# A change to a kernel

A Trainium2 kernel in raw Bass. Each change is traced through the code before it is run; then its result is given, and at the end why.

## The inputs

From the reference program:

~~~python
D_MODEL = 1024
BATCH = 1
SEQ = 512
DEPTH = 2
N_A_LAYERS = DEPTH // 2
N_B_LAYERS = DEPTH - N_A_LAYERS
FOX_HEADS = 16
FOX_HEAD_DIM = D_MODEL // FOX_HEADS
FOX_WIDTH = FOX_HEADS * FOX_HEAD_DIM
FOX_IN_COLS = 3 * FOX_WIDTH + FOX_HEADS
MLA_HEADS = 8
QK_NOPE_DIM = 128
QK_ROPE_DIM = 64
V_HEAD_DIM = 128
Q_LORA_RANK = 384
KV_LORA_RANK = 256
ROPE_BASE = 10000.0
D_FF = 4 * D_MODEL
Q_BLOCK = 128
EPS = 1e-6
DEPTH_2 = 1
N_BRANCH = 4
MIX = D_MODEL // 4
ML_HEADS = 4
ML_DH = MIX // ML_HEADS
ML_CHUNK = 64
GLA_HEADS = 4
GLA_DH = MIX // GLA_HEADS
GLA_RANK = 16
GLA_TAU = 16.0
GLA_CHUNK = 16
CONF_WIDTH = 31
SC_WIDTH = 3
FFN_WIDTH = 3
FFN_HIDDEN = ((8 * D_MODEL // 3 + 255) // 256) * 256
IN_WIDTH = sum(w for _, w in IN_SPLITS)
_drawn_inputs = setup_inputs
def setup_inputs(seed=0):
    out = dict(first_inputs(seed))
    for name, value in second_inputs(seed + 1).items():
        if name != "x":
            out[name + "_2"] = value
    return out
def setup_inputs(seed=0):
    import zlib
    import numpy as np
    out = dict(_drawn_inputs(seed))
    spreads = {}
    factors = {'norm_mix_g': 3.139,
     'kv_norm_g': 8.0,
     'mla_kv_a_norm_g': 7.94,
     'mla_q_a_norm_g': 8.0,
     'tm_post_g_2': 3.706,
     'cm_pre_g_2': 2.943,
     'cm_post_g_2': 4.022,
     'ml_i_bias_2': 64.0,
     'ml_f_bias_2': 51.592,
     'ml_norm_g_2': 8.0,
     'gla_a_bias_2': 6.506,
     'gla_norm_g_2': 8.0,
     'conf_dw_b_2': 8.0,
     'conf_ln_g_2': 8.0,
     'conf_ln_b_2': 44.5,
     'conf_out_b_2': 30.17,
     'merge_gate_b_2': 8.0}
    for name, (base, spread) in spreads.items():
        noise = np.random.default_rng([zlib.crc32(name.encode()), seed]).standard_normal(out[name].shape)
        drawn = base * np.exp(spread * noise) if base else spread * noise
        out[name] = __import__('jax').numpy.asarray(drawn.astype(out[name].dtype))
    for name, factor in factors.items():
        out[name] = (out[name] * factor).astype(out[name].dtype)
    return out
~~~

## The kernel

This version passes the check below. Parts that the changes do not touch are left out, as marked.

~~~python
from contextlib import ExitStack
import numpy as np
import concourse.bass as bass
from concourse import mybir
F32 = mybir.dt.float32
F32R = mybir.dt.float32r
BF16 = mybir.dt.bfloat16
I32 = mybir.dt.int32
ACT = mybir.ActivationFunctionType
ALU = mybir.AluOpType
AX_X = mybir.AxisListType.X
P = 128
T = 512
D = 1024
KT = D // P
PANEL = KT * P
QB = T // P
EPS = 1e-6
BIG = 1e30
FOX_HEADS = 16
# ... lines 21 to 29 left out
QKT = Q_RANK // P
# ... lines 31 to 36 left out
HEADS = 4
DH = MIX // HEADS
# ... lines 39 to 45 left out
HID = ((8 * D // 3 + 255) // 256) * 256
HID_T = HID // P
BRANCHES = 4
F_ROW, I_ROW, A_ROW = 0, 32, 64
MIX_T = MIX // P
CONF = 2
SC = CONF + 2 * MIX_T
ML = SC + 3 * MIX_T
GLA = ML + 4 * MIX_T
# ... lines 55 to 60 left out
PANEL0, at = {}, 0
for _name, _n in RUNS:
# ... lines 63 to 68 stand in the diff
FF_ORDER = (("u", 0), ("u", 1), ("d", 0), ("u", 2), ("d", 1), ("u", 3), ("d", 2), ("d", 3))
# ... lines 70 to 78 left out
VEC, at = {}, 0
for _name, _n in VEC_COLS:
    VEC[_name] = at
    at += _n
N_VEC = at
def panels(w):
    k, n = w.shape
    return w.reshape(k // P, P, n // P, P).transpose(2, 1, 0, 3).reshape(-1)
# ... lines 87 to 89 left out
def lay_out(i):
# ... lines 91 to 95 left out
        for part in range(3):
# ... lines 97 to 100 left out
        up, down = f["ffn_w_up"][layer], f["ffn_w_down"][layer]
# ... lines 102 to 107 left out
    s.append(panels(np.concatenate([w, swapped], axis=1)))
# ... lines 109 to 119 left out
    at = 8 * MIX + 2 * HEADS
# ... lines 121 to 124 left out
    narrow = np.zeros((D, P), np.float32)
    narrow[:, F_ROW:F_ROW + HEADS], narrow[:, I_ROW:I_ROW + HEADS] = w_if[:, HEADS:], w_if[:, :HEADS]
    narrow[:, A_ROW:A_ROW + GLA_RANK] = w_a
    for half in range(2):
        s.append(one_panel(narrow[half * D // 2:(half + 1) * D // 2]))
    gla = np.concatenate([gla[:, 3 * MIX:], gla[:, :3 * MIX]], axis=1)
    for part in (conf, sc, ml, gla):
# ... lines 132 to 136 left out
    for j in range(KT):
        cols = slice(j * P, (j + 1) * P)
        if j + 1 < KT:
# ... lines 140 to 151 stand in the diff
            s.append(panels(down[first[c] * P:first[c + 1] * P]))
# ... lines 153 to 200 left out
        self.sem, self.count, self.moved = sem, 0, 0
# ... lines 202 to 212 left out
def program(nc, d, out, crow):
    with ExitStack() as ctx:
        def sb(name, shape, dt=F32):
            return ctx.enter_context(nc.sbuf_tensor(name, shape, dt))
        def sem(name):
            return ctx.enter_context(nc.semaphore(name))
        x = sb("x", [P, KT, T])
        b_hi = [sb(f"b_hi{i}", [P, KT, T], F32R) for i in range(3)]
        with nc.sbuf_tensor("early", [P, KT, T], F32) as early:
            pass
        b_lo = [sb(f"b_lo{i}", [P, KT, T], F32R) for i in (2, 0, 1)]
        b_lo = [b_lo[1], b_lo[2], b_lo[0]]
        w_raw = [sb(f"w_raw{i}", [P, PANEL]) for i in range(2)]
        w_hi = [sb(f"w_hi{i}", [P, PANEL], F32R) for i in range(2)]
        w_lo = [sb(f"w_lo{i}", [P, PANEL], F32R) for i in range(2)]
        vec = sb("vec", [P, N_VEC])
# ... lines 229 to 234 left out
        arena = sb("arena", [P, ARENA, T])
        last_vt = sb("last_vt", [P, 3 * DH])[:]
        bank = [ctx.enter_context(nc.psum_tensor(f"bank{i}", [P, T], F32)) for i in range(8)]
        acc = bank[0:2]
        s_bank = bank[2:5]
        t_bank = bank[5:7]
        c_bank = bank[7]
        def ar(i, n=1):
            return arena[:, i:i + n, :].rearrange("p a t -> p (a t)")
        def col(name, k=0):
            return vec[:, VEC[name] + k:VEC[name] + k + 1]
        rstd, ssum = ar(0), ar(2)
        sq = [ar(3), ar(4)]
        eps = col("eps")
# ... lines 249 to 252 left out
        ada_w = [ar(10, 2), ar(12, 2)]
# ... lines 254 to 259 stand in the diff
        ka = [[ar(10 + 2 * m + h) for h in range(2)] for m in range(2)]
# ... lines 261 to 281 left out
        sq_g, ssum_g, rstd_f = [ar(12), ar(13)], ar(14), ar(31)
        mod_t = [ar(8 + i) for i in range(4)]
        mod_y = [ar(12 + i) for i in range(4)]
# ... lines 285 to 323 left out
        y_at = 16
        sq_u, sq_x, x_u = [ar(24), ar(25)], [ar(26), ar(27)], ar(7)
        ssum_u, ssum_xu, ssum_x = ar(28), ar(29), ar(30)
        cm_mean, rstd_cm = ar(1), ar(31)
        mean_bank = t_bank + [s_bank[2]]
# ... lines 329 to 334 stand in the diff
        rmin, rsum, rinv = small[:, 0:8], small[:, 8:16], small[:, 16:24]
        P_AT = [P * i * (i + 1) // 2 for i in range(QB)]
# ... lines 337 to 345 left out
        mm_done, acc_free = sem("mm_done"), sem("acc_free")
        prep_hi, prep_lo = sem("prep_hi"), sem("prep_lo")
# ... lines 348 to 356 left out
        ada_cin, ada_silu, ada_done = sem("ada_cin"), sem("ada_silu"), sem("ada_done")
# ... lines 358 to 360 left out
        x_done = sem("x_done")
# ... lines 362 to 368 stand in the diff
# ... lines 369 to 383 left out
        gate_early, gate_done, branch_read, merge_out, merge_hi, merge_lo = (
            sem(n) for n in ("gate_early", "gate_done", "branch_read", "merge_out", "merge_hi", "merge_lo"))
# ... lines 386 to 390 left out
        TILE0, before = {}, 0
# ... lines 392 to 394 left out
        FREE0 = dict(TILE0, w_o=TILE0["mix_in"], ffn2=TILE0["mix_in"] + KT)
# ... lines 396 to 398 left out
        PREP0 = {"fox": 0, "ff_a": KT, "mla": 2 * KT, "cq": 3 * KT, "ckv": 3 * KT + QKT,
                 "ff_b": 3 * KT + KVKT + QKT}
# ... lines 401 to 407 left out
        FFN2_STEPS, first = [], 0
# ... lines 409 to 507 left out
        def _(pe):
# ... lines 509 to 518 left out
            def panel_ready(g):
                pe.wait_ge(w_lo_done, g + 1)
# ... lines 521 to 523 left out
            def tile(g, t, slot, buf, n=KT, before_k=None, free=None):
                panel_ready(g)
                bank_free(t if free is None else free)
                products(acc[slot][:], slot, n, lambda k: b_hi[buf][:, k, :],
                         lambda k: b_lo[buf][:, k, :], 0, P, before_k=before_k).then_inc(mm_done, 1)
# ... lines 529 to 541 left out
            def segment(run, first, n, buf, lead=None, before_k=None, depth=KT, begun=False):
                g0, t0, f0 = PANEL0[run] + first, TILE0[run] + first, FREE0[run] + first
                start = 1 if begun else 0
                if lead is not None or before_k is not None:
                    tile(g0, t0, 0, buf, n=depth, before_k=before_k, free=f0)
                    if lead is not None:
                        lead()
                    tile(g0 + 1, t0 + 1, 1, buf, n=depth, free=f0 + 1)
                    start = 1
                with pe.Fori(start, n // 2) as half:
                    for s in range(2):
                        tile(2 * half + (g0 + s), 2 * half + (t0 + s), s, buf, n=depth, free=2 * half + (f0 + s))
# ... lines 554 to 777 left out
            for s in range(2):
# ... lines 779 to 797 stand in the diff
                if not (isinstance(i, int) and i < 4):
# ... lines 799 to 806 stand in the diff
# ... lines 807 to 1011 left out
            with pe.Fori(2, KT // 2) as jj:
                merge_tile(2 * jj, 0)
# ... lines 1014 to 1044 stand in the diff
                    products(acc[s][:], s, KT, lambda k: b_hi[0][:, k, :], lambda k: b_lo[0][:, k, :], 0, P).then_inc(mm_done, 1)
                with pe.Fori(EARLY_W // 2 + 1, FFN2_CHUNKS[0]) as half:
                    for s in range(2):
                        tile(2 * half + (g0 + s), 2 * half + (TILE0["ffn2"] + s), s, 0, free=2 * half + (f0 + s))
# ... lines 1049 to 1059 left out
        def _(act):
            def split(half, slot, width, used, to=None):
                act.wait_ge(w_in[slot], 16 * half + 16)
                if used is not None:
                    act.wait_ge(mm_done, used)
                to = w_hi[slot][:, 0:width] if to is None else to
                nc.scalar.activation(to, w_raw[slot][:, 0:width], ACT.Copy).then_inc(w_hi_done, 1)
            def segment(run, first, n, mid, before0, before1, before2=None, fresh=0, width=PANEL, last=1):
                half0, t0 = (PANEL0[run] + first) // 2, TILE0[run] + first
                if fresh < 1:
                    split(half0, 0, width, t0 - last)
                before0()
                if fresh < 2:
                    split(half0, 1, width, t0)
                before1()
                start = 1
                if before2 is not None:
                    split(half0 + 1, 0, width, t0 + 1)
                    before2()
                    mid(0, 0)
                    mid(1, 1)
                    split(half0 + 1, 1, width, t0 + 2)
                    mid(2, 0)
                    start = 2
                else:
                    mid(0, 0)
                with act.Fori(start, n // 2) as half:
                    split(half + half0, 0, width, 2 * half + (t0 - 1))
                    mid(2 * half - 1, 1)
                    split(half + half0, 1, width, 2 * half + t0)
                    mid(2 * half, 0)
# ... lines 1091 to 1102 left out
            def x_tile(k):
                return x[:, bass.ds(k, 1), :].rearrange("p a t -> p (a t)")
# ... lines 1105 to 1110 left out
            def root(norm, dst=rstd, bias=eps):
                act.wait_ge(norm_sum, NORM[norm] + 1)
                inverse_root(dst, c_bank[:], bias, norm_rstd)
# ... lines 1114 to 1223 left out
            def ffn(run, hid, before, norm, last_mid):
                for i, (what, c) in enumerate(FF_ORDER):
# ... lines 1226 to 1238 left out
                    else:
                        segment(run, i * KT, KT, mid, lambda: before(KT - 1, 1), nothing)
                    before = mid
# ... lines 1242 to 1247 stand in the diff
                    ready_root()
            last_a = prepare_x("mla", TILE0["ff_a"] + 7 * KT, ("mix_g1", "kv_g"), ((0, 1), (0, 0)))
            before = ffn("ff_a", (1, 2), out_a, "ff_a", last_a)
# ... lines 1251 to 1300 left out
            def squares_of(norm, src, ready, count):
                def mid(j, s):
                    act.wait_ge(prep_lo, j + (PREP0[norm] - 1))
                    act.wait_ge(ready, j + (count + 1))
                    act.activation(sq[s], src(j), ACT.Square).then_inc(prep_hi, 1)
                return mid
            def y_tile(j):
# ... lines 1308 to 1333 stand in the diff
            def narrow():
                act.wait_ge(mm_done, t0 + 2)
                f, i = slice(F_ROW, F_ROW + HEADS), slice(I_ROW, I_ROW + HEADS)
                act.activation(row_z, s_bank[2][f, :], ACT.Identity, bias=col("ml_bf")[f, :])
                act.activation(row_u, s_bank[2][i, :], ACT.Identity, bias=col("ml_bi")[i, :])
                act.activation(gla_a, s_bank[2][A_ROW:A_ROW + GLA_RANK, :], ACT.Copy).then_inc(rows_in, 1)
# ... lines 1340 to 1422 left out
            beside = {15: short_high,
# ... lines 1424 to 1427 left out
# ... lines 1428 to 1438 stand in the diff
                    act.wait_ge(sc_out, 2)
                if i - 1 == GLA + 2:
# ... lines 1441 to 1515 left out
            def gate_of(j, m, b):
# ... lines 1517 to 1521 left out
                act.activation(gate_at(j, m, b), bank[:], ACT.Sigmoid,
                               bias=vec[:, bass.ds(j + (VEC["gate_b"] + b * KT), 1)]).then_inc(gate_done, 1)
            def merged_high(j, m):
# ... lines 1525 to 1530 stand in the diff
                    split(5 * jj + (half0 + i // 2), i % 2, PANEL, 8 * j + (t0 + used))
                    if p == 1:
# ... lines 1533 to 1538 stand in the diff
            merge_tile(3, 1, 1)
            with act.Fori(2, KT // 2) as jj:
                merge_tile(2 * jj, jj, 0)
# ... lines 1542 to 1579 stand in the diff
            for what, c, first in FFN2_STEPS:
                n, f0 = FFN2_CHUNKS[c], FREE0["ffn2"] + first
                hid_buf, hid0 = b_hi[1 + c % 2], HID0["ffn2"] + HID_AT[c]
                half0, t0 = (PANEL0["ffn2"] + first) // 2, TILE0["ffn2"] + first
                if what == "u":
# ... lines 1585 to 1591 left out
                    def gate_hidden(j, f0=f0, hid_j=HID_AT[c]):
                        act.wait_ge(acc_free, 2 * j + (f0 + 1))
                        act.activation(hid_a, hid_a, ACT.Silu).then_inc(hid_silu, 1)
                    def hidden_high(j, hid_j=HID_AT[c], buf=hid_buf):
                        act.wait_ge(hid_out, j + (hid_j + 1))
                        act.activation(buf[:, bass.ds(j, 1), :].rearrange("p a t -> p (a t)"), hid_v, ACT.Copy)\
# ... lines 1598 to 1606 stand in the diff
                        tap(1, 0, bank=up_bank[2:4])
                        tap(1, 1, bank=up_bank[2:4])
# ... lines 1609 to 1641 left out
        def _(dve):
            steps = Steps(dve_step)
            def own(ins):
# ... lines 1645 to 1651 stand in the diff
                def panel(half, s):
                    if not (isinstance(half, int) and half == 0 and s < fresh):
# ... lines 1654 to 1682 left out
            def x_tile(k):
                return x[:, bass.ds(k, 1), :].rearrange("p a t -> p (a t)")
# ... lines 1685 to 1699 left out
            def root_set(norm):
                dve.wait_ge(norm_rstd, NORM[norm] + 1)
# ... lines 1702 to 1831 left out
# ... lines 1832 to 1837 stand in the diff
                    def relu(j, s, t0=t0, c=c):
                        n = j + (HID0[run] + c * KT)
                        dve.wait_ge(mm_done, j + (t0 + 1))
# ... lines 1841 to 1851 left out
                    def lead1():
                        post(KT - 1, 1)
                        if i == 1:
# ... lines 1855 to 1860 stand in the diff
                        now = add_to_x(t0), last_post if c == FF_CHUNKS - 1 else nothing
                    segment(run, i * KT, KT, *now, lead0, lead1, (lambda: root_set(norm)) if i == 0 else None,
                            beside=beside if 1 <= i < 7 else None)
# ... lines 1864 to 1959 left out
            def add_squares(norm):
                def post(j, s):
                    dve.wait_ge(prep_hi, j + (PREP0[norm] + 1))
                    dve.wait_ge(prep_lo, j + PREP0[norm])
                    dve.tensor_tensor(ssum, ssum, sq[s], ALU.add).then_inc(prep_lo, 1)
# ... lines 1965 to 2007 stand in the diff
            def gate_sums():
                dve.wait_ge(row_ln, 2)
                own(dve.scalar_tensor_tensor(row_z, row_z, 0.0, row_b, ALU.min, ALU.subtract))
                own(dve.tensor_tensor_scan(row_b, row_z, row_z, 0.0, ALU.add, ALU.min))
                dve.tensor_tensor(row_u, row_u, row_b, ALU.subtract).then_inc(row_u_done, 1)
            def gate_maxima():
                dve.wait_ge(row_u_done, 1)
                own(dve.tensor_tensor_scan(row_z, row_u, row_u, 0.0, ALU.max, ALU.max))
                dve.tensor_scalar(row_z, row_z, -1.0, None, ALU.mult).then_inc(row_max, 1)
                dve.wait_ge(row_max, 1)
                dve.tensor_tensor(row_b, row_z, row_b, ALU.subtract).then_inc(row_floor, 1)
# ... lines 2019 to 2045 left out
            def finish_x(first):
                for k in (first, first + 1):
                    dve.scalar_tensor_tensor(x[:, k, :], x[:, k, :], col("final_g", k), rstd_f, ALU.mult, ALU.mult)\
                       .then_inc(x_done, 1)
# ... lines 2050 to 2104 left out
            def head_norm(i, src, root, dst, gain, gates):
# ... lines 2106 to 2108 left out
                else:
                    dve.tensor_tensor(dst, src, root, ALU.mult).then_inc(head_h, 1)
                    dve.wait_ge(head_h, i + 1)
                dve.scalar_tensor_tensor(dst, dst, gain, gates, ALU.mult, ALU.mult).then_inc(head_out, 1)
# ... lines 2113 to 2120 stand in the diff
                      21: lambda: (gates_by_key(), conf_deviations()),
# ... lines 2122 to 2127 left out
            def panels(first, last):
                for i in range(first, last):
# ... lines 2130 to 2136 stand in the diff
            dve.wait_ge(dve_step, steps.count)
            dve.sem_inc(conv_done, 2)
# ... lines 2139 to 2202 left out
            def branches(j, m):
# ... lines 2204 to 2219 left out
                dve.tensor_tensor(merged[m], merged[m], gate_at(j, m, 3), ALU.add).then_inc(merge_out, 1)
            def merged_low(j, m):
# ... lines 2222 to 2227 stand in the diff
                    split(5 * jj + (half0 + i // 2), i % 2)
                    if p == 0:
# ... lines 2230 to 2235 stand in the diff
                steps.enter(jj - 2, 4)
                merge_tile(2 * jj, jj, 0)
                merge_tile(2 * jj + 1, jj, 1)
            steps.leave(KT // 2 - 2)
# ... lines 2240 to 2245 stand in the diff
                    dve.tensor_copy(y_tile(j), acc[s][:]).then_inc(acc_free, 1)
                return evac
            def mixed_sums(j):
                s = j % 2
                def into(sums, src):
                    return dve.tensor_tensor(sums, sums, src, ALU.add) if j else dve.tensor_copy(sums, src)
# ... lines 2252 to 2279 stand in the diff
            dve.wait_ge(mix_mean, 2)
            own(dve.scalar_tensor_tensor(cm_mean, mean_bank[1][:], 2.0, cm_mean, ALU.mult, ALU.add))
            own(dve.tensor_tensor(cm_mean, cm_mean, rstd, ALU.mult))
            dve.wait_ge(mix_mean, 3)
            own(dve.tensor_tensor(cm_mean, mean_bank[2][:], cm_mean, ALU.add))
            dve.tensor_scalar(cm_mean, cm_mean, 0.0, None, ALU.max).then_inc(norm_sum, 1)
            def added(k):
                return steps.mark(dve.tensor_tensor(ar(y_at + k), ar(y_at + k), rstd, ALU.mult))
# ... lines 2288 to 2314 stand in the diff
                y = [ar(y_at + k) for k in range(KT)]
# ... lines 2316 to 2322 left out
            for what, c, first in FFN2_STEPS:
                n, f0 = FFN2_CHUNKS[c], FREE0["ffn2"] + first
                half0, t0 = (PANEL0["ffn2"] + first) // 2, TILE0["ffn2"] + first
                if what == "u":
# ... lines 2327 to 2345 left out
# ... lines 2346 to 2355 stand in the diff
                        product(1)
# ... lines 2357 to 2379 left out
                else:
# ... lines 2381 to 2385 left out
                    def start_down(lead1=lead1, c=c):
                        lead1()
                        if c == len(FFN2_CHUNKS) - 1:
# ... lines 2389 to 2396 stand in the diff
            lead1()
# ... lines 2398 to 2413 left out
~~~

## The check

Each version is built for the chip and then run in the instruction-level simulator with its race detector on. The run must end, and the outputs must be finite and agree with the reference within bounds. A version can fail by a data race, a semaphore race, a deadlock, NaN or inf, wrong values, a read of memory that it has not written, or a refusal by the build. The simulator fills memory that was never written with NaN and refuses most reads of bytes that still belong to an earlier tile.

## Change 1, to the kernel above

~~~diff
--- before.py
+++ after.py
@@ -63,6 +63,7 @@
     PANEL0[_name] = at
     at += _n
 N_PANELS = at
+W_O_AT, EARLY_AT = (0, 1, 2, 3, 6, 7, 10, 11), (4, 5, 8, 9)
 Q_COLS = QKT * (NOPE + 2 * ROPE)
 KV_COLS = KVKT * (NOPE + VDIM)
 FFN2_CHUNKS = (8, 8, HID_T - 16)
@@ -140,12 +141,16 @@
             gate_panels(j + 1)
         branch = [f[n][0][:, cols] for n in ("w_ml_out_2", "w_gla_out_2", "w_conf_out_2", "w_sc_out_2")]
         s.append(one_panel(np.concatenate(branch, axis=0)))
-    s.append(panels(f["w_o_2"][0]))
     up, down = f["ffn_w_up_2"][0], f["ffn_w_down_2"][0]
     first = np.cumsum((0,) + FFN2_CHUNKS)
+    begun = len(EARLY_AT) // 2
+    mixed = {at: f["w_o_2"][0][:, j * P:(j + 1) * P] for j, at in enumerate(W_O_AT)}
+    mixed.update({at: up[:, (p % 2) * HID + p // 2 * P:(p % 2) * HID + (p // 2 + 1) * P] for p, at in enumerate(EARLY_AT)})
+    for at in range(len(mixed)):
+        s.append(panels(mixed[at]))
     for what, c in FFN2_ORDER:
         if what == "u":
-            for j in range(first[c], first[c + 1]):
+            for j in range(first[c] if c else begun, first[c + 1]):
                 s.append(panels(up[:, j * P:(j + 1) * P]))
                 s.append(panels(up[:, HID + j * P:HID + (j + 1) * P]))
         else:
@@ -254,6 +259,7 @@
         ada_p = ar(14, 2)
         ada_c = ar(16, 2)
         mod = sb("mod", [P, 6 * KT])
+        final_w = sb("final_w", [P, KT])
         fq, fk = [ar(6), ar(7)], [ar(8), ar(9)]
         c_row = [[ar(10 + 2 * m + h) for h in range(2)] for m in range(2)]
         qa = [[ar(6 + 2 * m + h) for h in range(2)] for m in range(2)]
@@ -329,6 +335,7 @@
         EARLY_W = 4
         early_hi, early_lo = ([b[1][:, 2 * p:2 * p + 2, :].rearrange("p a t -> p (a t)") for p in range(EARLY_W)]
                               for b in (b_hi, b_lo))
+        narrow_hi, narrow_lo = ([e[1][:, h * PANEL // 2:(h + 1) * PANEL // 2] for h in range(2)] for e in (early_hi, early_lo))
         up_bank = acc + s_bank[0:2]
         hid_a, hid_v = ar(8), ar(9)
         ml_s_std = ar(31)
@@ -362,7 +369,8 @@
         start_sq, start_sum = sem("start_sq"), sem("start_sum")
         out_done = sem("out_done")
         const2_in, pads_set = sem("const2_in"), sem("pads_set")
-        both_sum, u_sum, xu_sum, mix_mean = (sem(n) for n in ("both_sum", "u_sum", "xu_sum", "mix_mean"))
+        u_out, u_sum, xu_sum, mix_mean = (sem(n) for n in ("u_out", "u_sum", "xu_sum", "mix_mean"))
+        x_sq, x_sum, res_sq, res_sum, gain_step = (sem(n) for n in ("x_sq", "x_sum", "res_sq", "res_sum", "gain_step"))
         mod_ready, h_tmp, h_hi, h_lo = (sem(n) for n in ("mod_ready", "h_tmp", "h_hi", "h_lo"))
         mix_free, rows_in = sem("mix_free"), sem("rows_in")
         pad_ready, conv_done = sem("pad_ready"), sem("conv_done")
@@ -779,19 +787,25 @@
                 begin("mla_out", s, 0, MLA_HEADS - 1, MLA_HEADS)
             segment("mla_out", 0, KT, 0, begun=True)
             ffn("ff_b", 1, (0, 2), "ff_b")
-            pe.wait_ge(both_sum, 1)
             sum_squares("x2", PREP0["final"] + KT, ssum_g)
             g0 = PANEL0["mix_in"]
-            for half in range(2):
-                panel_ready(g0 + half)
-                for k in range(KT // 2):
-                    f = half * (KT // 2) + k
-                    pe.wait_ge(h_lo, f + 1)
-                    whi, wlo = w_hi[half][:, k * P:(k + 1) * P], w_lo[half][:, k * P:(k + 1) * P]
-                    nc.tensor.matmul(s_bank[2][:], whi, b_hi[0][:, f, :], start=(f == 0), stop=False)
-                    nc.tensor.matmul(s_bank[2][:], whi, b_lo[0][:, f, :], start=False, stop=False)
-                    last = nc.tensor.matmul(s_bank[2][:], wlo, b_hi[0][:, f, :], start=False, stop=(f == KT - 1))
-                last.then_inc(mm_done, 1)
+            panel_ready(g0 + 2)
+            for f in range(KT):
+                half, w, n = f // (KT // 2), slice(f * P, (f + 1) * P), slice(f % (KT // 2) * P, (f % (KT // 2) + 1) * P)
+                pe.wait_ge(h_hi, f + 1)
+                for dst, hi, lo in ((s_bank[2], narrow_hi[half][:, n], narrow_lo[half][:, n]),
+                                    (acc[0], early_hi[0][:, w], early_lo[0][:, w])):
+                    nc.tensor.matmul(dst[:], hi, b_hi[0][:, f, :], start=(f == 0), stop=False, skip_group_check=True)
+                    nc.tensor.matmul(dst[:], lo, b_hi[0][:, f, :], start=False, stop=False, skip_group_check=True)
+                pe.wait_ge(h_lo, f + 1)
+                last = nc.tensor.matmul(s_bank[2][:], narrow_hi[half][:, n], b_lo[0][:, f, :], start=False, stop=(f == KT - 1),
+                                        skip_group_check=True)
+                if f % (KT // 2) == KT // 2 - 1:
+                    last.then_inc(mm_done, 1)
+                last = nc.tensor.matmul(acc[0][:], early_hi[0][:, w], b_lo[0][:, f, :], start=False, stop=(f == KT - 1),
+                                        skip_group_check=True)
+            last.then_inc(mm_done, 1)
+            pe.wait_ge(x_sum, KT + 2)
             sum_squares("final", PREP0["final"] + KT)
             def mix_tile(i, slot):
                 panel_ready(i + g0)
@@ -799,8 +813,7 @@
                     pe.wait_ge(mix_free, i - 3)
                 products(acc[slot][:], slot, KT, lambda k: b_hi[0][:, k, :], lambda k: b_lo[0][:, k, :], 0, P)\
                     .then_inc(mm_done, 1)
-            for s in range(2):
-                mix_tile(2 + s, s)
+            mix_tile(3, 1)
             with pe.Fori(2, GLA // 2) as half:
                 for s in range(2):
                     mix_tile(2 * half + s, s)
@@ -1014,31 +1027,40 @@
                 merge_tile(2 * jj + 1, 1)
             branch_tiles(KT - 1, 1)
             pe.wait_ge(branch_read, BRANCHES * (KT - 1) + 1)
-            segment("w_o", 0, KT, 2, before_k=lambda k: pe.wait_ge(merge_lo, k + 1))
+            for j in range(KT):
+                tile(PANEL0["w_o"] + W_O_AT[j], TILE0["w_o"] + j, j % 2, 2,
+                     before_k=(lambda k: pe.wait_ge(merge_lo, k + 1)) if j == 0 else None, free=FREE0["w_o"] + j)
             sum_squares("mix_y", PREP0["mix_y"] + KT)
-            for i, (sums, src) in enumerate(((u_sum, ssum_u), (xu_sum, ssum_xu), (xu_sum, ssum_x))):
+            for i, (sums, src) in enumerate(((u_sum, ssum_u), (xu_sum, ssum_xu), (res_sum, ssum_x))):
                 pe.wait_ge(sums, KT)
                 nc.tensor.matmul(mean_bank[i][:], mean_sq[:], src, start=True, stop=True).then_inc(mix_mean, 1)
             def first_hidden():
                 g0, f0 = PANEL0["ffn2"], FREE0["ffn2"]
                 panel_ready(g0 + EARLY_W - 1)
                 bank_free(f0 + 1)
+                def two(p, f):
+                    w = slice(f * P, (f + 1) * P)
+                    nc.tensor.matmul(up_bank[p][:], early_hi[p][:, w], b_hi[0][:, f, :], start=(f == 0), stop=False,
+                                     skip_group_check=True)
+                    nc.tensor.matmul(up_bank[p][:], early_lo[p][:, w], b_hi[0][:, f, :], start=False, stop=False,
+                                     skip_group_check=True)
+                def third(p, f):
+                    ins = nc.tensor.matmul(up_bank[p][:], early_hi[p][:, f * P:(f + 1) * P], b_lo[0][:, f, :], start=False,
+                                           stop=(f == KT - 1), skip_group_check=True)
+                    if f == KT - 1:
+                        ins.then_inc(mm_done, 1)
                 for k in range(KT + 1):
                     if k < KT:
+                        pe.wait_ge(h_hi, KT + k + 1)
+                        for p in range(2):
+                            two(p, k)
                         pe.wait_ge(h_lo, KT + k + 1)
-                    for p in range(EARLY_W):
-                        f = k - p // 2
-                        if not 0 <= f < KT:
-                            continue
-                        w = slice(f * P, (f + 1) * P)
-                        nc.tensor.matmul(up_bank[p][:], early_hi[p][:, w], b_hi[0][:, f, :], start=(f == 0), stop=False,
-                                         skip_group_check=True)
-                        nc.tensor.matmul(up_bank[p][:], early_hi[p][:, w], b_lo[0][:, f, :], start=False, stop=False,
-                                         skip_group_check=True)
-                        last = nc.tensor.matmul(up_bank[p][:], early_lo[p][:, w], b_hi[0][:, f, :], start=False,
-                                                stop=(f == KT - 1), skip_group_check=True)
-                        if f == KT - 1:
-                            last.then_inc(mm_done, 1)
+                        for p in range(2):
+                            third(p, k)
+                    if k:
+                        for p in range(2, EARLY_W):
+                            two(p, k - 1)
+                            third(p, k - 1)
                 for s in range(2):
                     panel_ready(g0 + EARLY_W + s)
                     pe.wait_ge(acc_free, f0 + s + 1)
@@ -1242,6 +1264,14 @@
                 return before
             def start(norm):
                 root(norm)
+                if norm == "ff_b":
+                    gain = vec[:, VEC["final_g"]:VEC["final_g"] + KT]
+                    act.activation(final_w[:], gain, ACT.Square).then_inc(gain_step, 1)
+                    act.wait_ge(gain_step, 1)
+                    act.activation(final_w[:], final_w[:], ACT.Ln, bias=eps).then_inc(gain_step, 1)
+                    act.wait_ge(gain_step, 2)
+                    act.activation(final_w[:], final_w[:], ACT.Exp, scale=0.5).then_inc(gain_step, 1)
+                    act.wait_ge(gain_step, 3)
                 if norm == "ff_a":
                     act.wait_ge(ada_cin, 16)
                     act.activation(ada_c, ada_c, ACT.Silu).then_inc(ada_silu, 1)
@@ -1308,26 +1338,24 @@
                 return arena[:, bass.ds(j + y_at, 1), :].rearrange("p a t -> p (a t)")
             def last_b(j, s):
                 act.wait_ge(prep_lo, j + (PREP0["final"] - 1))
+                act.wait_ge(x_sum, j + 1)
                 act.wait_ge(acc_free, j + (TILE0["ff_b"] + 7 * KT + 1))
-                act.activation(sq_g[s], x_tile(j), ACT.Square, scale=vec[:, bass.ds(j + VEC["final_g"], 1)])
-                act.activation(sq[s], x_tile(j), ACT.Square).then_inc(prep_hi, 1)
+                act.activation(sq_g[s], x_tile(j), ACT.Square, scale=final_w[:, bass.ds(j, 1)]).then_inc(prep_hi, 1)
+                act.activation(sq[s], x_tile(j), ACT.Square).then_inc(x_sq, 1)
             before = ffn("ff_b", (0, 2), out_b, "ff_b", last_b)
-            before(KT - 1, 1)
             half0, t0 = PANEL0["mix_in"] // 2, TILE0["mix_in"]
             for s in range(2):
-                split(half0, s, PANEL // 2, t0 - 1 + s)
+                split(half0, s, PANEL // 2, None, narrow_hi[s])
+            before(KT - 1, 1)
+            split(half0 + 1, 0, PANEL, None, early_hi[0])
             root("x2", rstd, col("eps2"))
             act.wait_ge(mod_ready, 1)
-            def modulate(n0, shift, scale):
-                for k in range(KT):
-                    act.wait_ge(h_tmp, n0 + k + 1)
-                    if n0 + k >= 4:
-                        act.wait_ge(h_lo, n0 + k - 3)
-                    by = dict(bias=mod[:, shift * KT + k:shift * KT + k + 1], scale=mod[:, scale * KT + k:scale * KT + k + 1])
-                    act.activation(b_hi[0][:, k, :], mod_t[k % 4], ACT.Identity, **by)
-                    act.activation(mod_y[k % 4], mod_t[k % 4], ACT.Identity, **by).then_inc(h_hi, 1)
-            modulate(0, 0, 1)
-            root("final", rstd_f)
+            def shifted(n0, k, shift):
+                act.wait_ge(h_tmp, n0 + k + 1)
+                act.activation(b_hi[0][:, k, :], mod_t[k % 4], ACT.Identity, bias=mod[:, shift * KT + k:shift * KT + k + 1])\
+                   .then_inc(h_hi, 1)
+            for k in range(KT):
+                shifted(0, k, 0)
             def read(i, dst, func, scale=1.0):
                 act.wait_ge(mm_done, t0 + i + 1)
                 act.activation(dst, acc[i % 2][:], func, scale=scale).then_inc(mix_free, 1)
@@ -1428,11 +1456,12 @@
                       25: lambda: weights(3),
                       26: lambda: (conf_high(), squares(0, ml_h, ml_s, 1)),
                       27: lambda: (split(PANEL0["merge"] // 2, 0, PANEL, TILE0["merge"] - 1), ready_root(), squares_root(0, ml_s))}
-            for i in range(2, GLA + 8):
+            split(half0 + 1, 1, PANEL, t0)
+            root("final", rstd_f)
+            narrow()
+            read(2, *plan[0])
+            for i in range(4, GLA + 8):
                 split(half0 + i // 2, i % 2, PANEL, t0 + i - 1)
-                if i == 2:
-                    narrow()
-                    continue
                 if i in before:
                     before[i]()
                 if i - 1 == GLA:
@@ -1525,6 +1554,11 @@
                 act.wait_ge(merge_out, j + 1)
                 act.activation(b_hi[2][:, bass.ds(j, 1), :].rearrange("p a t -> p (a t)"), merged[m], ACT.Copy)\
                    .then_inc(merge_hi, 1)
+            def x_squares(k, m):
+                if not (isinstance(k, int) and k < 2):
+                    act.wait_ge(res_sum, k - 1)
+                act.wait_ge(x_done, KT)
+                act.activation(sq_x[m], x_tile(k), ACT.Square).then_inc(res_sq, 1)
             def merge_tile(j, jj, m):
                 for p, used in enumerate((-8, -4, -3, -2, -1)):
                     i = 5 * m + p - 1
@@ -1533,6 +1567,8 @@
                         merged_high(j - 2, m)
                     if p >= 1:
                         gate_of(j, m, p - 1)
+                    if p == 2:
+                        x_squares(j - 2, m)
             gate_of(1, 1, 2)
             gate_of(1, 1, 3)
             merge_tile(2, 1, 0)
@@ -1542,38 +1578,53 @@
                 merge_tile(2 * jj + 1, jj, 1)
             split(half0 + (5 * KT - 1) // 2, 1, PANEL, t0 + 8 * KT - 8)
             merged_high(KT - 2, 0)
+            for k in range(KT - 2, KT):
+                x_squares(k, k % 2)
             ready_root()
             def mixed(j):
                 s, gain = j % 2, mod[:, 2 * KT + j:2 * KT + j + 1]
-                if j >= 2:
-                    act.wait_ge(u_sum, j - 1)
-                act.activation(sq_x[s], x[:, j, :], ACT.Square)
                 act.wait_ge(prep_lo, j + (PREP0["mix_y"] - 1))
                 act.wait_ge(mm_done, j + (TILE0["w_o"] + 1))
                 act.activation(sq[s], acc[s][:], ACT.Square).then_inc(prep_hi, 1)
-                act.activation(sq_u[s], acc[s][:], ACT.Square, scale=gain)
-                act.activation(ar(y_at + j), acc[s][:], ACT.Copy, scale=gain).then_inc(acc_free, 1)
-            half0, t0 = PANEL0["w_o"] // 2, TILE0["w_o"]
+                act.activation(ar(y_at + j), acc[s][:], ACT.Copy, scale=gain).then_inc(u_out, 1)
+                if j >= 2:
+                    act.wait_ge(u_sum, j - 1)
+                act.activation(sq_u[s], acc[s][:], ACT.Square, scale=gain).then_inc(acc_free, 1)
+            def w_o_split(j, used):
+                split((PANEL0["w_o"] + W_O_AT[j]) // 2, j % 2, PANEL, used)
+            def early_split(p):
+                split((PANEL0["w_o"] + EARLY_AT[p]) // 2, p % 2, PANEL, None, early_hi[p])
+            t0 = TILE0["w_o"]
             up0 = PANEL0["ffn2"] // 2
-            split(half0, 0, PANEL, t0 - BRANCHES)
-            split(half0, 1, PANEL, t0)
+            up0 = PANEL0["ffn2"] // 2
+            w_o_split(0, t0 - BRANCHES)
+            w_o_split(1, t0)
             merged_high(KT - 1, 1)
-            for j in range(KT):
-                if j < KT - 2:
-                    split(half0 + (j + 2) // 2, j % 2, PANEL, t0 + j + 1)
-                mixed(j)
-                if j == KT - 3:
-                    split(up0, 0, PANEL, None, early_hi[0])
-                if j == KT - 2:
-                    split(up0, 1, PANEL, None, early_hi[1])
-                    split(up0 + 1, 0, PANEL, None, early_hi[2])
+            w_o_split(2, t0 + 1)
+            mixed(0)
+            w_o_split(3, t0 + 2)
+            early_split(0)
+            mixed(1)
+            early_split(1)
+            w_o_split(4, t0 + 3)
+            mixed(2)
+            w_o_split(5, t0 + 4)
+            early_split(2)
+            mixed(3)
+            early_split(3)
+            w_o_split(6, t0 + 5)
+            mixed(4)
+            w_o_split(7, t0 + 6)
+            mixed(5)
+            mixed(6)
+            split(up0 + 2, 0, PANEL, t0 + 7)
+            mixed(7)
             root("mix_y")
-            split(up0 + 1, 1, PANEL, None, early_hi[3])
+            split(up0 + 2, 1, PANEL, t0 + 8)
             act.wait_ge(norm_sum, NORM["cm"] + 1)
             inverse_root(rstd_cm, cm_mean, eps, norm_rstd)
             for k in range(KT):
-                act.wait_ge(h_tmp, KT + k + 1)
-                act.activation(b_hi[0][:, k, :], mod_t[k % 4], ACT.Identity, bias=mod[:, 3 * KT + k:3 * KT + k + 1]).then_inc(h_hi, 1)
+                shifted(KT, k, 3)
                 if k == 2:
                     act.preload_act_table_set("silu_and_others")
             lead0 = lead1 = nothing
@@ -1598,9 +1649,7 @@
                            .then_inc(hid_hi, 1)
                     start = 1
                     if c == 0:
-                        split(half0 + 2, 0, PANEL, None)
                         tap(0, 0)
-                        split(half0 + 2, 1, PANEL, None)
                         tap(0, 1)
                         gate_hidden(0)
                         hidden_high(0)
@@ -1645,7 +1694,7 @@
                 dve.wait_ge(dve_step, steps.mark(ins))
             def split(half, slot, width=PANEL, early=None):
                 dve.wait_ge(w_hi_done, 2 * half + (slot + 1))
-                lo, hi = (w_lo[slot][:, 0:width], w_hi[slot][:, 0:width]) if early is None else (early_lo[early], early_hi[early])
+                lo, hi = (w_lo[slot][:, 0:width], w_hi[slot][:, 0:width]) if early is None else early
                 dve.tensor_tensor(lo, w_raw[slot][:, 0:width], hi.bitcast(F32), ALU.subtract).then_inc(w_lo_done, 1)
             def segment(run, first, n, evac, post, before0, before1, before2=None, fresh=0, beside=None, width=PANEL):
                 half0 = (PANEL0[run] + first) // 2
@@ -1832,6 +1881,15 @@
             out_a, post_a = add_to_x(TILE0["fox_out"]), prepare_x("ff_a", ("ff_g0",), ((0,), (0,)))
             segment("fox_out", 0, KT, out_a, post_a, nothing, lambda: low_context(FOX_PAIRS - 1, 1, FOX_PAIRS), nothing,
                     fresh=2)
+            def conditions():
+                dve.wait_ge(ada_done, 6 * KT)
+                own(dve.tensor_tensor(mod[:], mod[:], vec[:, VEC["ada_b"]:VEC["ada_b"] + 6 * KT], ALU.add))
+                for i, gain, plus in ((1, "tm_pre_g", 1.0), (2, "tm_post_g", 0.0), (4, "cm_pre_g", 1.0), (5, "cm_post_g", 0.0)):
+                    part = mod[:, i * KT:(i + 1) * KT]
+                    last = dve.scalar_tensor_tensor(part, part, plus, vec[:, VEC[gain]:VEC[gain] + KT], ALU.add, ALU.mult)
+                own(last)
+                part = mod[:, KT:2 * KT]
+                dve.tensor_tensor(part, part, vec[:, VEC["final_g"]:VEC["final_g"] + KT], ALU.mult).then_inc(mod_ready, 1)
             def ffn(run, hid, evac, post, norm, last_post, beside):
                 for i, (what, c) in enumerate(FF_ORDER):
                     t0 = TILE0[run] + i * KT
@@ -1855,6 +1913,8 @@
                             clear()
                             if norm == "ff_b":
                                 clear(ssum_g)
+                                dve.sem_inc(x_sum, 2)
+                                conditions()
                     if what == "u":
                         now = relu, low
                     else:
@@ -1965,43 +2025,43 @@
                 return post
             def y_tile(j):
                 return arena[:, bass.ds(j + y_at, 1), :].rearrange("p a t -> p (a t)")
-            def add_both(j, s):
+            def sum_weighted(j, s):
                 dve.wait_ge(prep_hi, j + (PREP0["final"] + 1))
                 dve.wait_ge(prep_lo, j + PREP0["final"])
-                dve.tensor_tensor(ssum, ssum, sq[s], ALU.add)
                 dve.tensor_tensor(ssum_g, ssum_g, sq_g[s], ALU.add).then_inc(prep_lo, 1)
+            def sum_plain(j, s):
+                dve.wait_ge(x_sq, j + 1)
+                dve.wait_ge(x_sum, j + 2)
+                dve.tensor_tensor(ssum, ssum, sq[s], ALU.add).then_inc(x_sum, 1)
+            def add_both(j, s):
+                sum_weighted(j, s)
+                sum_plain(j, s)
             evac, post = ffn("ff_b", (0, 2), out_b, post_b, "ff_b", add_both, None)
+            half0, t0 = PANEL0["mix_in"] // 2, TILE0["mix_in"]
+            post(KT - 2, 0)
+            for s in range(2):
+                split(half0, s, PANEL // 2, (narrow_lo[s], narrow_hi[s]))
             evac(KT - 1, 1)
-            post(KT - 2, 0)
-            post(KT - 1, 1)
-            dve.wait_ge(prep_lo, PREP0["final"] + KT)
-            dve.scalar_tensor_tensor(ssum_g, ssum, EPS, ssum_g, ALU.mult, ALU.add).then_inc(both_sum, 1)
-            half0, t0 = PANEL0["mix_in"] // 2, TILE0["mix_in"]
-            for s in range(2):
-                split(half0, s, PANEL // 2)
-            dve.wait_ge(ada_done, 6 * KT)
-            own(dve.tensor_tensor(mod[:], mod[:], vec[:, VEC["ada_b"]:VEC["ada_b"] + 6 * KT], ALU.add))
-            for i, gain, plus in ((1, "tm_pre_g", 1.0), (2, "tm_post_g", 0.0), (4, "cm_pre_g", 1.0), (5, "cm_post_g", 0.0)):
-                part = mod[:, i * KT:(i + 1) * KT]
-                last = dve.scalar_tensor_tensor(part, part, plus, vec[:, VEC[gain]:VEC[gain] + KT], ALU.add, ALU.mult)
-            own(last)
-            part = mod[:, KT:2 * KT]
-            dve.tensor_tensor(part, part, vec[:, VEC["final_g"]:VEC["final_g"] + KT], ALU.mult).then_inc(mod_ready, 1)
+            sum_weighted(KT - 1, 1)
+            sum_plain(KT - 1, 1)
+            split(half0 + 1, 0, early=(early_lo[0], early_hi[0]))
             root_set("x2")
-            def modulate(n0, row):
-                def normed(k):
-                    if n0 + k >= 4:
-                        dve.wait_ge(h_hi, n0 + k - 3)
-                    dve.tensor_tensor(mod_t[k % 4], x[:, k, :], row, ALU.mult).then_inc(h_tmp, 1)
-                for k in range(2):
-                    normed(k)
-                for k in range(KT):
-                    if k + 2 < KT:
-                        normed(k + 2)
-                    dve.wait_ge(h_hi, n0 + k + 1)
-                    dve.tensor_tensor(b_lo[0][:, k, :], mod_y[k % 4], b_hi[0][:, k, :].bitcast(F32), ALU.subtract)\
-                       .then_inc(h_lo, 1)
-            modulate(0, rstd)
+            def normed(n0, k, scale, row):
+                if n0 + k >= 4:
+                    dve.wait_ge(h_lo, n0 + k - 3)
+                dve.scalar_tensor_tensor(mod_t[k % 4], x[:, k, :], mod[:, scale * KT + k:scale * KT + k + 1], row, ALU.mult, ALU.mult)\
+                   .then_inc(h_tmp, 1)
+            def low_part(n0, k, shift):
+                dve.wait_ge(h_hi, n0 + k + 1)
+                dve.scalar_tensor_tensor(b_lo[0][:, k, :], mod_t[k % 4], mod[:, shift * KT + k:shift * KT + k + 1],
+                                         b_hi[0][:, k, :].bitcast(F32), ALU.add, ALU.subtract).then_inc(h_lo, 1)
+            for k in range(2):
+                normed(0, k, 1, rstd)
+            for k in range(KT):
+                if k + 2 < KT:
+                    normed(0, k + 2, 1, rstd)
+                low_part(0, k, 0)
+            split(half0 + 1, 1)
             def head_gates():
                 dve.wait_ge(rows_in, 1)
                 dve.scalar_tensor_tensor(row_b, row_z, -1.0, row_z, ALU.mult, ALU.max).then_inc(row_abs, 1)
@@ -2113,8 +2173,7 @@
             def head_low(i, src):
                 dve.wait_ge(head_hi, i + 1)
                 dve.tensor_tensor(b_lo[1][:, i, :], src, b_hi[1][:, i, :].bitcast(F32), ALU.subtract).then_inc(head_lo, 1)
-            beside = {2: lambda: root_set("final"), 3: head_gates,
-                      4: gate_sums, 5: lambda: (gate_maxima(), finish_x(0)),
+            beside = {4: lambda: (head_gates(), root_set("final"), gate_sums()), 5: lambda: (gate_maxima(), finish_x(0)),
                       6: lambda: (gated(0), finish_x(2)), 7: lambda: (gated(1), finish_x(4)),
                       12: lambda: short(0), 13: lambda: short(1),
                       20: lambda: (finish_x(6), sc_low(0), sc_low(1)),
@@ -2130,7 +2189,7 @@
                     split(half0 + i // 2, i % 2)
                     if i in beside:
                         beside[i]()
-            panels(2, 8)
+            panels(4, 8)
             long_taps(8, 2, 1)
             panels(12, 14)
             long_taps(14, 3, 1 + 4 * TAPS)
@@ -2222,6 +2281,13 @@
                 dve.wait_ge(merge_hi, j + 1)
                 dve.tensor_tensor(b_tile(b_lo[2], j), merged[m], b_tile(b_hi[2], j).bitcast(F32), ALU.subtract)\
                    .then_inc(merge_lo, 1)
+            def x_sums(k, m):
+                dve.wait_ge(res_sq, k + 1)
+                if isinstance(k, int) and k == 0:
+                    dve.tensor_copy(ssum_x, sq_x[m]).then_inc(res_sum, 1)
+                else:
+                    dve.wait_ge(res_sum, k)
+                    dve.tensor_tensor(ssum_x, ssum_x, sq_x[m], ALU.add).then_inc(res_sum, 1)
             def merge_tile(j, jj, m):
                 for p in range(5):
                     i = 5 * m + p - 1
@@ -2230,6 +2296,8 @@
                         branches(j - 2, m)
                     if p == 1:
                         merged_low(j - 2, m)
+                    if p == 3:
+                        x_sums(j - 2, m)
             merge_tile(2, 1, 0)
             merge_tile(3, 1, 1)
             with dve.Fori(2, KT // 2) as jj:
@@ -2240,6 +2308,8 @@
             split(half0 + (5 * KT - 1) // 2, 1)
             branches(KT - 2, 0)
             merged_low(KT - 2, 0)
+            for k in range(KT - 2, KT):
+                x_sums(k, k % 2)
             def keep(t0):
                 def evac(j, s):
                     dve.wait_ge(mm_done, j + (t0 + 1))
@@ -2252,28 +2322,42 @@
                 dve.wait_ge(prep_hi, j + (PREP0["mix_y"] + 1))
                 dve.wait_ge(prep_lo, j + PREP0["mix_y"])
                 into(ssum, sq[s]).then_inc(prep_lo, 1)
-                dve.wait_ge(acc_free, j + (FREE0["w_o"] + 1))
+                dve.wait_ge(u_out, j + 1)
                 if j:
                     dve.wait_ge(xu_sum, j)
                 product = steps.mark(dve.tensor_tensor(x_u, x[:, j, :], ar(y_at + j), ALU.mult))
-                into(ssum_x, sq_x[s])
+                dve.wait_ge(acc_free, j + (FREE0["w_o"] + 1))
                 into(ssum_u, sq_u[s]).then_inc(u_sum, 1)
                 dve.wait_ge(dve_step, product)
                 into(ssum_xu, x_u).then_inc(xu_sum, 1)
-            half0, up0 = PANEL0["w_o"] // 2, PANEL0["ffn2"] // 2
-            split(half0, 0)
+            def w_o_split(j):
+                split((PANEL0["w_o"] + W_O_AT[j]) // 2, j % 2)
+            def early_split(p):
+                split((PANEL0["w_o"] + EARLY_AT[p]) // 2, p % 2, early=(early_lo[p], early_hi[p]))
+            up0 = PANEL0["ffn2"] // 2
+            w_o_split(0)
             branches(KT - 1, 1)
-            split(half0, 1)
+            w_o_split(1)
             merged_low(KT - 1, 1)
-            for j in range(KT):
-                if j < KT - 2:
-                    split(half0 + (j + 2) // 2, j % 2)
-                mixed_sums(j)
-                if j == KT - 3:
-                    split(up0, 0, early=0)
-                if j == KT - 2:
-                    split(up0, 1, early=1)
-                    split(up0 + 1, 0, early=2)
+            w_o_split(2)
+            mixed_sums(0)
+            w_o_split(3)
+            early_split(0)
+            mixed_sums(1)
+            early_split(1)
+            w_o_split(4)
+            mixed_sums(2)
+            w_o_split(5)
+            early_split(2)
+            mixed_sums(3)
+            early_split(3)
+            w_o_split(6)
+            mixed_sums(4)
+            w_o_split(7)
+            mixed_sums(5)
+            mixed_sums(6)
+            split(up0 + 2, 0)
+            mixed_sums(7)
             root_set("mix_y")
             dve.wait_ge(mix_mean, 1)
             own(dve.tensor_tensor(cm_mean, mean_bank[0][:], rstd, ALU.mult))
@@ -2288,27 +2372,20 @@
             def x_new(k):
                 dve.wait_ge(dve_step, to_add[k])
                 dve.tensor_tensor(x[:, k, :], x[:, k, :], ar(y_at + k), ALU.add).then_inc(x_done, 1)
-            def normed(k):
+            def normed_new(k):
                 dve.wait_ge(x_done, KT + k + 1)
-                if k >= 4:
-                    dve.wait_ge(h_hi, KT + k - 3)
-                dve.scalar_tensor_tensor(mod_t[k % 4], x[:, k, :], mod[:, 4 * KT + k:4 * KT + k + 1], rstd_cm, ALU.mult, ALU.mult)                   .then_inc(h_tmp, 1)
-            def low_part(k):
-                dve.wait_ge(h_hi, KT + k + 1)
-                dve.scalar_tensor_tensor(b_lo[0][:, k, :], mod_t[k % 4], mod[:, 3 * KT + k:3 * KT + k + 1],
-                                         b_hi[0][:, k, :].bitcast(F32), ALU.add, ALU.subtract).then_inc(h_lo, 1)
-            to_add = {0: added(0)}
-            split(up0 + 1, 1, early=3)
-            to_add[1] = added(1)
+                normed(KT, k, 4, rstd_cm)
+            to_add = {k: added(k) for k in range(2)}
             x_new(0)
             root_set("cm")
             for k in range(KT):
-                normed(k)
+                normed_new(k)
                 if k + 2 < KT:
                     to_add[k + 2] = added(k + 2)
                 if k + 1 < KT:
                     x_new(k + 1)
-                low_part(k)
+                low_part(KT, k, 3)
+            split(up0 + 2, 1)
             def add_normed(scale):
                 def scaled(k):
                     return steps.mark(dve.tensor_tensor(y[k], y[k], rstd, ALU.mult))
@@ -2346,10 +2423,8 @@
                     start = 1
                     if c == 0:
                         taps(0, 0)
-                        split(half0 + 2, 0)
                         taps(0, 1)
                         product(0)
-                        split(half0 + 2, 1)
                         hidden_low(0)
                         taps(1, 0, bank=up_bank[2:4])
                         taps(1, 1, bank=up_bank[2:4])
@@ -2389,8 +2464,8 @@
                             clear()
                     segment("ffn2", first, KT, evac, post, lead0, start_down, width=n * P)
                     def lead0(evac=evac, post=post):
+                        post(KT - 2, 0)
                         evac(KT - 1, 1)
-                        post(KT - 2, 0)
                     def lead1(post=post):
                         post(KT - 1, 1)
             lead0()
~~~

### Trace

1. Hunks in order.
   - Constants `W_O_AT`, `EARLY_AT`; the packing of `w_o_2` and the first four up panels.
   - New SBUF `final_w` [P, 8] and views `narrow_hi/lo` inside `early_hi/lo[1]`.
   - Semaphores `u_out`, `x_sq`, `x_sum`, `res_sq`, `res_sum`, `gain_step`; `both_sum` goes.
   - PE: narrow and mix tile 2 interleaved into `s_bank[2]` and `acc[0]`; `w_o` unrolled; `first_hidden` reordered.
   - ScalarE: `final_w`, `last_b`, early splits, `shifted`, mix loop from 4, `x_squares`, `mixed`.
   - VectorE: `conditions`, split sums, `normed`/`low_part`, `beside`, `x_sums`, `mixed_sums`, and the order inside `lead0`.

2. Does packing match consumption? Positions 0..11 hold w_o at 0,1,2,3,6,7,10,11 and early at 4,5,8,9. Slot parity is j%2 and p%2 in both lists. `PANEL0["ffn2"]` is `PANEL0["w_o"]+8`, so position 12 is ffn2 panel 4, and chunk 0 is packed from `begun` = 2, pair 2. ScalarE splits 0,1,2,3,4,5,6,7,8,9,10,11,12,13 in ascending order; VectorE issues the same sequence. The counts `2*half+slot+1` hold, and the removed `half0+2` splits are exactly 12 and 13.

3. Could narrow weights overwrite live data in `b_hi[1]`? It is ff_b's input, read by "u" tiles; the last "u" is order index 5. The narrow split follows `mid(6)` of index 7, which waits `acc_free` for that tile. Closed. Widths: `narrow_hi[h]` covers 512 columns and n is four blocks of 128. `early_hi[0]` is columns 0:2, disjoint from 2:4.

4. Does the handoff around the last ff_b tile cycle? ScalarE: mid(6), narrow 0, narrow 1, mid(7), panel 2. VectorE: post(6), narrow 0 and 1, evac(7), sums for 7, panel 2. Each VectorE wait names an earlier ScalarE item; mid(7) needs evac(7), which needs only the finished matmul. No cycle.

5. `x_sum` arithmetic. `sem_inc(x_sum, 2)` gives 2. `last_b(0)` waits 1; `last_b(4)` waits 5 = 2 + three sums, so sum 2 has released `sq[0]`; `last_b(7)` waits 8, sum 5 done. `sum_plain(j)` waits j+2, its own predecessor. PE waits 10 = 2+8. Does the bare increment outrun `clear()`? The body of `clear` is left out; the former first add had no counted increment for the clear either, since PREP0 moves by the number of tiles that each norm prepares, so completion is likely taken inside it. Not decidable further.

6. Is `sq_g` protected? `last_b` waits `prep_lo` at j-1 relative, `sum_weighted` increments it. sum x²(g²+EPS) equals the old combination; `final_w` = exp(0.5 ln(g²+eps)), each in-place step waits `gain_step`, 3 before use. Values match.

7. `conditions` now runs inside ff_b. It waits `ada_done` 6*KT. `ada_w` occupies ar(10..13), later `ka` of MLA, so the products appear to precede ff_b; the lines producing `ada_done` are left out. VectorE reads `mod` in `normed` without waiting on `mod_ready`. Is that an unguarded same-engine read? The Trainium skill's VectorE page warns that DRAIN does not make read-after-write safe. Between them, however, `sum_weighted` waits for `prep_lo` increments of later VectorE instructions, on a strictly FIFO engine. ScalarE waits `mod_ready` 1. Closed.

8. Ring `mod_t`. normed(4) waits h_lo 1: low_part(0) done, itself after shifted(0). In round two k=0 waits 5, already true. VectorE calculates (t+shift)-hi, ScalarE t+shift; algebra agrees.

9. PE mix start. Tile f=0: h_hi 1, high products; h_lo 1, third products. mm_done rises after f=3, after f=7, then for acc[0]: t0+1, t0+2, t0+3. `narrow` waits t0+2, `read(2)` t0+3. Interleaved groups lie in different banks, so each `start` clears only its own bits. `acc[0]` was evacuated before h_tmp 1 on VectorE. Panel 3 waits mm_done t0; panel 4 waits t0+3; mix_tile(4) waits mix_free 1.

10. Was anything lost from ScalarE's old i=3? `before` is left out; only a key 3 would be skipped. VectorE moved `head_gates` to key 4, ahead of `gate_sums`, and split 4 on ScalarE precedes `before[4]`. `root("final")` needs PE's final sum, which needs no panel 3. No visible cycle.

11. Head writes into `b_hi[1]` come after read(2), hence after PE's reads of the narrow and early weights.

12. `x_squares`: k=0,1 wait only x_done 8; k=2 waits res_sum 1; k=5 waits 4; k=7 waits 6, meaning sum 5 released `sq_x[1]`. `x_sums(k)` waits res_sq k+1 and res_sum k. PE waits 8. ar(26), ar(27) and ar(30) are now written during merge, earlier than before. Do gates or head outputs still live there? `gate_at`, `merged` and their addresses are left out, so this remains the open risk.

13. w_o phase. Split j=4 waits t0+3, tile 2, which needs acc_free from mixed(0), earlier on ScalarE. Split 7 waits t0+6, tile 5, needing mixed(3). Split 12 waits t0+7, tile 6, needing mixed(4). All precede. `early_split(0)` follows mixed(0), whose mm_done wait covers the branch tiles that read `b_hi[1]`.

14. `mixed_sums(j)`: `u_out` j+1 covers the y row; `xu_sum` j frees `x_u`; `acc_free` covers `sq_u`; `u_sum` j-1 guards rewriting `sq_u[s]`. `acc_free` now rides the last bank read.

15. `first_hidden`: incs arrive p=0,1 at k=7, then p=2,3 at k=8, the old order. hidden 0 overwrites `early_hi[0]` only after the p=0,1 groups finish. `lead0`: post(6) needs ScalarE mid(6), whose evac(6) is done inside the segment. No cycle.

16. The visible counts balance everywhere. The riskiest new access is ScalarE's write of narrow weights into `b_hi[1]`, closed by the `acc_free` wait in `last_b(6)`. Remaining doubt is arena rows 26, 27, 30 in hidden lines and a possible key 3; the forecast is a pass.

Verdict before the run: it passes the check (chance of passing: 75 in 100).

### Result

The version passed the check. It also gave the right result on a Trainium2 chip.

## Why change 1 passed

A near version failed with a data race:

~~~text
RaceCondition: Single-core race (core 0)
WRITE(arena) without proper synchronization with prior op READ(arena) which is DVE instruction #934, but this WRITE is only synchronized with DVE instructions through #932.
Prior Instruction I-11446 : DVE TensorScalarPtr wait:S[h_hi]>=1 out=[dt.float32r@b_lo0_set:[[4096, 128], [1, 512]]] in=[dt.float32@arena_set+4096:[[16384, 128], [1, 512]], dt.float32@mod_set:[[48, 128], [1, 1]], dt.float32@b_hi0_set:[[4096, 128], [1, 512]]] op0=AluOpType.add reverse0=False op1=AluOpType.subtract reverse1=False apply_transpose=False is_tensor_scalar_addr=False is_scalar_tensor_tensor=True is_tensor_tensor_scan=False negate_second_output=False  update:S[h_lo]++1
[cut]
~~~

From that version to this one:

~~~diff
--- before.py
+++ after.py
@@ -1458,6 +1458,6 @@
                       27: lambda: (split(PANEL0["merge"] // 2, 0, PANEL, TILE0["merge"] - 1), ready_root(), squares_root(0, ml_s))}
             split(half0 + 1, 1, PANEL, t0)
+            root("final", rstd_f)
             narrow()
-            root("final", rstd_f)
             read(2, *plan[0])
             for i in range(4, GLA + 8):
@@ -2049,5 +2049,5 @@
             def normed(n0, k, scale, row):
                 if n0 + k >= 4:
-                    dve.wait_ge(h_hi, n0 + k - 3)
+                    dve.wait_ge(h_lo, n0 + k - 3)
                 dve.scalar_tensor_tensor(mod_t[k % 4], x[:, k, :], mod[:, scale * KT + k:scale * KT + k + 1], row, ALU.mult, ALU.mult)\
                    .then_inc(h_tmp, 1)
~~~

The easiest place to break is the four-slot ring `mod_t`. Before the change, round one's low part on VectorE read `mod_y`, so ScalarE was the only reader of `mod_t` and a wait on `h_hi` freed the slot. Now `low_part` reads `mod_t[k % 4]` as well. VectorE issues normed 0, 1, 2, low 0, normed 3, low 1, normed 4, so `normed(0, 4, ...)` rewrites slot 0, which low 0 reads. The line `dve.wait_ge(h_lo, n0 + k - 3)` waits for `h_lo` 1, the completion of low 0, itself behind `h_hi` 1.

The near version waited on `h_hi` there, which proves only ScalarE's read. Its message names the unfinished read: a VectorE instruction with `wait:S[h_hi]>=1`, output `b_lo0_set`, update `S[h_lo]++1`, which is low 0, #934. The write is likely normed 4. Low 1's `h_hi` 2 leads through ScalarE back to normed 1, which fits "through #932". The rule comes from the message: a VectorE write needs synchronization (a wait or an explicit drain) that covers an earlier VectorE read of the same bytes.

The old second round also read `mod_t` behind an `h_hi` wait. There `dve.wait_ge(x_done, KT + k + 1)` protected it, since x_new(4) is issued after low 2. The moved `root("final", rstd_f)` has no part in this message.

The trace in hindsight. The forecast was right. Step 8 decided it: `normed(4)` waits `h_lo` 1, so low 0 has finished; round two's k=0 waits 5, which is low 4, the last reader of slot 0. It did not say that `h_hi` would fall short, and step 16 named the narrow weights as the riskiest access instead. Steps 5 (`clear`), 7 (`ada_done`), 10 (a key 3 in `before`) and 12 (rows 26, 27, 30) rested on left-out lines. The pass settles these for the checker, and the chip run gave the right result.

To carry over. When a change makes a second engine read a ring buffer, check that the wait before the slot's rewrite counts the last reader's completion, even when that reader is on the writer's own engine.
